# A change to a kernel

A Trainium2 kernel in raw Bass. Each change is traced through the code before it is run; then its result is given, and at the end why.

## The inputs

From the reference program:

~~~python
D_MODEL = 1024
BATCH = 1
SEQ = 512
DEPTH = 1
CHUNK = 64
EPS = 1e-6
NEG_INF = -1e30
CONV_CH = 512
CONV_K = 31
N_Q_HEADS = 8
N_KV_HEADS = 2
HEAD_DIM = 64
Q_GROUP = N_Q_HEADS // N_KV_HEADS
ATTN_WIDTH = N_Q_HEADS * HEAD_DIM
KV_WIDTH = N_KV_HEADS * HEAD_DIM
WINDOW = 128
WINDOW_CHUNKS = WINDOW // CHUNK
BAND = WINDOW_CHUNKS * CHUNK
N_BRANCH = 2
OFF_CONV = 0
OFF_Q = OFF_CONV + 2 * CONV_CH
OFF_K = OFF_Q + ATTN_WIDTH
OFF_V = OFF_K + KV_WIDTH
OFF_GATE = OFF_V + KV_WIDTH
IN_COLS = OFF_GATE + N_BRANCH * D_MODEL
PEER_HEADS = 8
PEER_NKEYS = 128
PEER_N = PEER_NKEYS * PEER_NKEYS
PEER_QDIM = 256
PEER_HALF = PEER_QDIM // 2
PEER_TOPK = 16
PEER_BLOCK = 128
N_MOD = 6
kernel_name = "hybrid_conv_swa_peer_block"
_drawn_inputs = setup_inputs
def setup_inputs(seed: int = 0) -> dict:
    key = jax.random.key(seed)
    ks = jax.random.split(key, 24)
    f32 = jnp.float32
    nrm = lambda k, shape, sc: jax.random.normal(k, shape, f32) * sc
    return {
        "x": nrm(ks[0], (BATCH, SEQ, D_MODEL), 1.0),
        "c": nrm(ks[1], (BATCH, D_MODEL), 1.0),
        "w_ada": nrm(ks[2], (DEPTH, D_MODEL, N_MOD * D_MODEL), D_MODEL ** -0.5),
        "b_ada": nrm(ks[3], (DEPTH, N_MOD * D_MODEL), 0.02),
        "g_norm1": 1.0 + nrm(ks[4], (DEPTH, D_MODEL), 0.02),
        "w_in": nrm(ks[5], (DEPTH, D_MODEL, IN_COLS), D_MODEL ** -0.5),
        "w_dw": nrm(ks[6], (DEPTH, CONV_K, CONV_CH), CONV_K ** -0.5),
        "b_dw": nrm(ks[7], (DEPTH, CONV_CH), 0.02),
        "ln_g": 1.0 + nrm(ks[8], (DEPTH, CONV_CH), 0.02),
        "ln_b": nrm(ks[9], (DEPTH, CONV_CH), 0.02),
        "w_conv_out": nrm(ks[10], (DEPTH, CONV_CH, D_MODEL), CONV_CH ** -0.5),
        "w_attn_out": nrm(ks[11], (DEPTH, ATTN_WIDTH, D_MODEL), ATTN_WIDTH ** -0.5),
        "attn_sinks": nrm(ks[12], (DEPTH, N_Q_HEADS), 0.5),
        "w_out": nrm(ks[13], (DEPTH, D_MODEL, D_MODEL), D_MODEL ** -0.5),
        "g_norm2": 1.0 + nrm(ks[14], (DEPTH, D_MODEL), 0.02),
        "w_pq": nrm(ks[15], (DEPTH, D_MODEL, PEER_HEADS * PEER_QDIM), D_MODEL ** -0.5),
        "sub_keys": nrm(ks[16], (DEPTH, PEER_HEADS, 2, PEER_NKEYS, PEER_HALF), PEER_HALF ** -0.5),
        "peer_u": nrm(ks[17], (DEPTH, PEER_N, D_MODEL), D_MODEL ** -0.5),
        "peer_v": nrm(ks[18], (DEPTH, PEER_N, D_MODEL), PEER_TOPK ** -0.5),
        "g_final": 1.0 + nrm(ks[19], (D_MODEL,), 0.02),
    }
def setup_inputs(seed=0):
    import zlib
    import numpy as np
    out = dict(_drawn_inputs(seed))
    spreads = {}
    factors = {'b_ada': 2.745,
     'g_norm1': 5.462,
     'b_dw': 6.081,
     'ln_g': 27.589,
     'ln_b': 27.118,
     'attn_sinks': 8.0,
     'g_norm2': 16.569,
     'g_final': 7.839}
    for name, (base, spread) in spreads.items():
        noise = np.random.default_rng([zlib.crc32(name.encode()), seed]).standard_normal(out[name].shape)
        drawn = base * np.exp(spread * noise) if base else spread * noise
        out[name] = jnp.asarray(drawn.astype(out[name].dtype))
    for name, factor in factors.items():
        out[name] = (out[name] * factor).astype(out[name].dtype)
    return out
~~~

## The kernel

This version passes the check below. Parts that the changes do not touch are left out, as marked.

~~~python
import math
import numpy as np
import concourse.bass as bass
from concourse import mybir
from contextlib import ExitStack
P = 128
D = 1024
T = 512
KT = D // P
TB = T // P
CT = 4
TAPS = 31
HEADS = 8
HD = 64
PAIRS = HEADS // 2
KEYS = 256
PH = 8
NK = 128
# ... lines 19 to 25 stand in the diff
NROWS = XTOK + SLOTS
UB = 62
VE = 124
EPS = 1e-6
DB = TB - 1
DT = DB * P
XT = NK
HT = 32
PIECES = DT // HT
PRING = 2
EVERY = 4
EARLY = XT // EVERY
GAP = 10
KEPT = 5
GPLACE = (6, 7, 0, 1, 2, 3, 6, 7, 2, 3)
GROUPS = DT // 4
SKIP = XTOK // 4
FIRST = SKIP // 8
BUILT = GROUPS - SKIP
BODY = 16
LATE = BODY - BODY // EVERY
FILLED = PIECES - FIRST
XB = FIRST * HT
ET = DT - XB
HALF = P - XB
ORDER = (0, 2, 1, 3)
GRUN = 8
TURNS = XT // BODY
# ... lines 54 to 62 left out
N_CONV = 1
# ... lines 64 to 71 left out
def build(nc, stream, wada, skT, xT, cols, rows, biasd, identd, puT, pu, pv, gmat, hsave, out):
    f32, f32r, i32, u32 = mybir.dt.float32, mybir.dt.float32r, mybir.dt.int32, mybir.dt.uint32
    ALU, ACT, AX = mybir.AluOpType, mybir.ActivationFunctionType, mybir.AxisListType
    NEG = -3.0e38
    with ExitStack() as ctx:
        def sb(name, shape, dt=f32):
            return ctx.enter_context(nc.sbuf_tensor(name, shape, dt))
        def sem(name):
            return ctx.enter_context(nc.semaphore(name))
# ... lines 81 to 85 left out
        wlo = place.enter_context(nc.sbuf_tensor("wlo", [P, 4, 2, KT, P], f32r))
        place.enter_context(nc.sbuf_tensor("under_alo", [P, 4 * D], f32))
        alo = place.enter_context(nc.sbuf_tensor("alo", [P, KT, T], f32r))
        ahi = place.enter_context(nc.sbuf_tensor("ahi", [P, KT, T], f32r))
        whi01 = place.enter_context(nc.sbuf_tensor("whi01", [P, 2, D], f32r))
        place.close()
        big = sb("big", [P, 22 * D])
# ... lines 93 to 96 left out
        low = sb("low", [P, 4 * D])
# ... lines 98 to 100 left out
        colv = sb("colv", [P, 208])
        ident = sb("ident", [P, P])
        ones = sb("ones", [P, P])
        eps = sb("eps", [P, 1])
        cond = sb("cond", [P, KT])
        mod = sb("mod", [P, 6 * KT])
        coef = sb("coef", [P, 2, KT])
        nsink = sb("nsink", [P, HEADS])
        attnT = sb("attnT", [P, PAIRS, T])
        place = ExitStack()
        wparts = place.enter_context(nc.sbuf_tensor("wparts", [P, 2, 2, D], f32r))
# ... lines 112 to 117 left out
        whi = [whi01[:, 0, :], whi01[:, 1, :], whi2[:, :], whi3[:, :]]
        ptsb = sb("ptsb", [P, 2, 4, P])
        place = ExitStack()
        graw = place.enter_context(nc.sbuf_tensor("graw", [P, 2, FILLED, GRUN, HT], f32))
        place.close()
        att = sb("att", [P, 8 * T])
        stats = sb("stats", [P, 2 * T])
        std, rstd = stats[:, 0:T], stats[:, T:2 * T]
        rowv = sb("rowv", [P, HEADS + D])
        vT = att[:, 0:T]
        vtok = att[:, 5 * T:6 * T].rearrange("p (b d) -> p b d", b=TB)
        sq = att[:, 6 * T:8 * T].rearrange("p (a t) -> p a t", a=2)
        ssb = att[:, 0:2 * T].rearrange("p (r e k) -> p r e k", r=2, e=2)
        pexp = att[:, 2 * T:4 * T].rearrange("p (r e k) -> p r e k", r=2, e=2)
        nmx = sb("nmx", [P, 2, 2])
        mx = sb("mx", [P, 2, 2])
        rs = sb("rs", [P, 2, 2])
        es = sb("es", [P, 2, 2])
# ... lines 136 to 142 stand in the diff
        zeros = sb("zeros", [P, P])
        ssum = sb("ssum", [P, TB])
        sstd = sb("sstd", [P, TB])
        srstd = sb("srstd", [P, TB])
        front = ExitStack()
        gates = front.enter_context(nc.sbuf_tensor("gates", [P, 2 * KT, T], f32))
        PADT = T + TAPS - 1
        WORK = CT * PADT + CT * T + 2 * T + PAIRS * T + T
        W = front.enter_context(nc.sbuf_tensor("work", [P, WORK], f32))
        u = W[:, 0:CT * PADT].rearrange("p (m t) -> p m t", m=CT)
        o0 = CT * PADT
        y = W[:, o0:o0 + CT * T].rearrange("p (m t) -> p m t", m=CT)
        o0 += CT * T
        sg = W[:, o0:o0 + 2 * T].rearrange("p (m t) -> p m t", m=2)
        o0 += 2 * T
        qT = W[:, o0:o0 + PAIRS * T].rearrange("p (m t) -> p m t", m=PAIRS)
        o0 += PAIRS * T
        kT = W[:, o0:o0 + T]
# ... lines 161 to 178 left out
        xs = sb("xs", [P, 2, KT, DT - XTOK], f32r)
        As = sb("As", [P, 2, 2 * ET], f32r)
        nrep = [low[:, (2 + q) * D:(3 + q) * D].rearrange("p (k c) -> p k c", k=KT) for q in range(2)]
        spread_at = big[:, 8 * D:10 * D].rearrange("p (q d) -> p q d", q=2)
        Us = sb("Us", [P, 2, 2, D], f32r)
        Vs = sb("Vs", [P, 2, 2, D], f32r)
        third = sb("third", [P, D])
# ... lines 186 to 215 left out
        eidx1 = att[:, 10 * DT:10 * DT + SLOTS].bitcast(i32)
        g2row = stats[:, :]
        early = big[:, 10 * D:10 * D + EARLY * ET].rearrange("p (n t) -> p n t", n=EARLY)
# ... lines 219 to 223 left out
        aside = att[:, 1216:1216 + (GAP - KEPT) * ET].rearrange("p (n t) -> p n t", n=GAP - KEPT)
        uraw = big[:, 0:2 * D].rearrange("p (s f) -> p s f", s=2)
        vraw = big[:, 2 * D:6 * D].rearrange("p (s a f) -> p s a f", s=2, a=2)
        row = big[:, 6 * D:10 * D].rearrange("p (s f) -> p s f", f=D)
        acc = low[:, 0:2 * D].rearrange("p (a d) -> p a d", a=2)
        acc_ext = [low[:, 2 * D:3 * D], low[:, 3 * D:4 * D], third[:, :], fourth]
        act_w = big[:, 21 * D + 2 * ET + P:21 * D + 2 * ET + P + NROWS]
        gath = [iotan[:, :], zeros[:, :], ones[:, :], big[:, 21 * D + 2 * ET:21 * D + 2 * ET + P]]
# ... lines 232 to 234 left out
        Vl = Us[:, 0, :, :]
        Al = xs[:, 0, :, :].rearrange("p k t -> p (k t)")[:, 0:2 * ET]
        def a_hi(A):
            return A[:, HALF:HALF + ET]
        gap_bank = [n if n < 2 else 6 + n % 2 for n in range(XT)]
        u_row = [row[:, q, :] for q in range(4)] + [low[:, q * D:(q + 1) * D] for q in range(4)]
        v_row = [row[:, q, :] for q in range(4)] + [big[:, (10 + q) * D:(11 + q) * D] for q in range(4)]
        gel = big[:, 21 * D:21 * D + 2 * ET].rearrange("p (s t) -> p s t", s=2)
# ... lines 243 to 281 left out
        dve_step = sem("dve_step")
# ... lines 283 to 286 left out
        merged = sem("merged")
        attn_projected, attn_merged = sem("attn_projected"), sem("attn_merged")
        sc_done, sc_ready, sc_free = sem("sc_done"), sem("sc_ready"), sem("sc_free")
        pos_ready, sel_free = sem("pos_ready"), sem("sel_free")
        pool_step = sem("pool_step")
        sm_in, sm_exp = sem("sm_in"), sem("sm_exp")
        gate_in, gate_copied, list_in = sem("gate_in"), sem("gate_copied"), sem("list_in")
        xhi_ready, xlo_ready = sem("xhi_ready"), sem("xlo_ready")
        oh_ready, oh_used, g_taken = sem("oh_ready"), sem("oh_used"), sem("g_taken")
        piece_out = [sem(f"piece_out{k}") for k in range(PRING)]
        side_done, side_free = sem("side_done"), sem("side_free")
        h_saved, h_here = [sem(f"h_saved{e}") for e in range(2)], sem("h_here")
        u_here, v_here, g_here = ([sem(f"{w}_here{e}") for e in range(2)] for w in "uvg")
        ugap_here = [sem(f"ugap_here{q}") for q in range(8)]
        early_moved, ulo_early = sem("early_moved"), sem("ulo_early")
        uhi_ready, ulo_ready, vhi_ready, vlo_ready = (sem(f"{w}_ready") for w in ("uhi", "ulo", "vhi", "vlo"))
        u_done, v_done = sem("u_done"), sem("v_done")
        gel_ready, a_ready, ahi_ready, alo_ready = (sem(f"{w}_ready") for w in ("gel", "a", "ahi", "alo"))
# ... lines 305 to 311 stand in the diff
        spread_ready, spread_done, spread_free, ext_ready, ext_here = sem("spread_ready"), sem("spread_done"), sem("spread_free"), sem("ext_ready"), sem("ext_here")
        y_sum, y_sq, y_std, y_out = sem("y_sum"), sem("y_sq"), sem("y_std"), sem("y_out")
        def pslot(k):
            return (k - FIRST) % PRING
        def stored(k):
            return 16 * sum(1 for q in range(FIRST, k) if pslot(q) == pslot(k))
        def all_stored(eng):
            for k in range(PIECES, PIECES + PRING):
# ... lines 320 to 325 stand in the diff
        @block.sync
        def _(sp):
            sp.dma_start(colv[:, :], cols).then_inc(small_here, 16)
            def load_pair(p):
                if p >= P_WOUT:
                    sp.wait_ge(pair_begun, p + 2)
                elif p >= 4:
                    sp.wait_ge(pair_begun, p - 2)
                sp.dma_start(wring[:, p % 4, :, :, :].rearrange("p a b c -> p (a b c)"), stream[p, :, :]
                             ).then_inc(w_here[p % 4], 16)
            def load_ada(i):
                c = ada_before(i)
                if c in DIRECT:
                    sp.wait_ge(ada_eaten, DIRECT.index(c) + 1)
                elif c >= 0:
                    sp.wait_ge(ada_used, taken(c))
                sp.dma_start(ada_slot(i), wada[i, :, :]).then_inc(ada_here[SLOT[i]], 16)
            sp.dma_start(hT, xT).then_inc(x_here, 16)
# ... lines 344 to 380 left out
            def load_u(n, e):
                sp.dma_start(uraw[:, e, :], puT[bass.ds(n, 1), :, :].rearrange("a p f -> (a p) f")
# ... lines 383 to 392 left out
            for j in range(BUILT):
# ... lines 394 to 412 left out
                if p == GROUPS - 5:
                    sp.wait_ge(piece_out[pslot(PIECES - 2)], stored(PIECES))
                    sp.wait_ge(g_last, 1)
                    for e in range(2):
                        sp.dma_start(vraw[:, e, :, :], pv[2 * e * P:(2 * e + 2) * P, :].rearrange("(a p) f -> p a f", p=P)
                                     ).then_inc(v_here[e], 16)
            def load_v(g, e):
                sp.wait_ge(vlo_ready, g * BODY + 2 * e + 2)
                sp.dma_start(vraw[:, e % 2, :, :],
                             pv[bass.ds((g * BODY + 2 * e) * P, 2 * P), :].rearrange("(a p) f -> p a f", p=P)
                             ).then_inc(v_here[e % 2], 16)
            def load_g(g, q, part):
                sp.wait_ge(a_ready, g * BODY + q * GRUN)
                h = slice(4 * part, min(4 * part + 4, FILLED))
                sp.dma_start(graw[:, (q + 1) % 2, h, :, :].rearrange("p h a t -> p h (a t)"),
                             gmat[FIRST:PIECES, :, bass.ds((g * BODY + q * GRUN) * HT, GRUN * HT)][h].rearrange("h p f -> p h f")
                             ).then_inc(g_here[(q + 1) % 2], 16)
            def load_turn(g, last=False, first=False):
                i = 0
                for e in range(BODY // 2):
                    if last and e == 7:
                        sp.wait_ge(a_ready, XT)
                        sp.dma_start(g2row, hsave[:, TB * D:(TB + 1) * D]).then_inc(h_here, 16)
                    if last and 2 <= e < 2 + TB:
                        sp.dma_start(h_tok[:, e - 2, :], hsave[:, (e - 2) * D:(e - 1) * D]).then_inc(h_here, 16)
                    if first and e == 2:
                        all_stored(sp)
                    if not (first and e < 2):
                        load_v(g, e)
                    if 2 <= e < 5:
                        load_g(g, 1, e - 2)
                    if e >= 5 and not last:
                        load_g(g, 2, e - 5)
                    for _ in range(1 if e % 2 else 2):
                        if not (last and i >= LATE - 2):
                            sp.wait_ge(ulo_ready, g * LATE + i + 1)
                            load_u(g * LATE + (EARLY + 2 + i), i % 2)
                        i += 1
            sp.wait_ge(ulo_early, EARLY - GAP + 1)
            load_turn(0, first=True)
            with sp.Fori(1, TURNS - 1) as g:
# ... lines 454 to 460 stand in the diff
                sp.dma_start(out[b * P:(b + 1) * P, :], yout[:, b, :]).then_inc(out_done, 16)
            sp.wait_ge(out_done, 16 * TB)
        @block.gpsimd
        def _(pool):
            nc.gpsimd.memset(ones[:, :], 1.0).then_inc(consts, 1)
            nc.gpsimd.memset(zeros[:, :], 0.0).then_inc(consts, 1)
            nc.gpsimd.memset(eps[:, :], EPS).then_inc(consts, 1)
            nc.gpsimd.memset(u[:, :, 0:TAPS - 1], 0.0).then_inc(consts, 1)
            nc.gpsimd.iota(iotan[:, :], pattern=[[1, NK]], base=0, channel_multiplier=0,
                           allow_small_or_imprecise_dtypes=True).then_inc(consts, 1)
            for k in range(KT):
                pool.wait_ge(xhi_ready, k + 1)
                nc.gpsimd.tensor_tensor(xs[:, 1, k, :], nT[:, k, P + XTOK:T], xs[:, 0, k, :].bitcast(f32), ALU.subtract
                                        ).then_inc(xlo_ready, 1)
            nc.gpsimd.sem_inc(sel_free, 1)
            STEPS = 9
            def select_half(h, e, half, done):
                n = [half * 5]
                def pstep(ins):
# ... lines 480 to 482 left out
                    nc.gpsimd.sem_inc(pool_turn, 1)
                dst = (isel, jsel)[half]
                x = hot[:, half]
                pstep(nc.gpsimd.tensor_tensor(x, x, vidf[e][:, :, half, :].unsqueeze(2)
                                              .broadcast_to([P, TB, TOPK, TOPK]), ALU.mult))
                for w in (8, 4, 2):
                    pstep(nc.gpsimd.tensor_tensor(x[:, :, :, 0:w], x[:, :, :, 0:w], x[:, :, :, w:2 * w],
                                                  ALU.add))
                i = nc.gpsimd.tensor_tensor(dst[:, :, bass.ds(h, 1), :].rearrange("p b a k -> p b (a k)"),
                                            x[:, :, :, 0], x[:, :, :, 1], ALU.add)
                if half == 0:
                    pstep(i)
                else:
                    i.then_inc(sel_free, 1)
            def select(h, e, done):
                pool.wait_ge(pos_ready, h + 1)
                select_half(h, e, 0, done)
                select_half(h, e, 1, done)
            with pool.Fori(0, PH // 2 - 1) as h2:
# ... lines 502 to 524 stand in the diff
                for q in range(NEXT):
                    for h in range(PH):
                        nc.gpsimd.dma_start(dst[h * EXT:(h + 1) * EXT, q * TOPK:(q + 1) * TOPK],
                                            src[q * EXT:(q + 1) * EXT, h * TOPK:(h + 1) * TOPK]).then_inc(ext_here, 16)
# ... lines 529 to 540 stand in the diff
                if n >= BANKS:
                    pe.wait_ge(bank_free[n % BANKS], n // BANKS)
                return ps[:, n % BANKS, :]
            def column_sum(o, sq0, k, count):
                pe.wait_ge(sq_ready, sq0 + k + 1)
                mm = nc.tensor.matmul(o, ones[:, :], sq[:, (sq0 + k) % 2, :], start=(k == 0), stop=(k == count - 1))
                mm.then_inc(sq_used if k < count - 1 else tile_done, 1)
            def column_sums(n, sq0, count):
                o = bank(n)
                for k in range(count):
                    column_sum(o, sq0, k, count)
            def mod_column(q, c):
                if q < 2:
                    m = c // CT * KT + q * CT + c % CT
                    return MOD[q][:, m:m + 1]
                return (MOD2 if q == 2 else MOD3 if q < 5 else MOD5)[:, q * KT + c:q * KT + c + 1]
            def eat(i):
                q, k = divmod(i, KT)
# ... lines 559 to 577 left out
            def three(o, j, k, begins=False):
                hi, lo = his(j)[:, k * P:(k + 1) * P], wlo[:, j // 2 % 4, j % 2, k, :]
                for w, a in ((hi, ahi), (hi, alo), (lo, ahi)):
                    mm = nc.tensor.matmul(o, w, a[:, k, :], start=(k == 0 and w is hi and a is ahi),
                                          stop=(k == KT - 1 and w is lo))
                    if begins and w is hi and a is ahi:
# ... lines 584 to 596 left out
            first = [bank(N_CONV + j) for j in range(4)]
            def first_tiles(p, k):
                pe.wait_ge(n1lo_ready, k + 1)
                for j in (2 * p, 2 * p + 1):
                    mm = three(first[j], j, k, begins=(j == 0 and k == 0 or j == 2 and k == CT))
# ... lines 602 to 707 left out
            for d in range(KT):
                pe.wait_ge(wout_lo, d + 1)
                o = bank(N_WOUT + d)
                for k in range(KT):
                    if d == 0:
                        pe.wait_ge(merged_lo, k + 1)
                    hi, lo = (wparts[:, d % 2, w, k * P:(k + 1) * P] for w in range(2))
                    for a, b in ((hi, 0), (hi, 1), (lo, 0)):
                        mm = nc.tensor.matmul(o, a, mparts[:, b, k, :], start=(k == 0 and a is hi and b == 0),
                                              stop=(k == KT - 1 and a is lo))
                        if d % 2 == 0 and k == 0 and a is hi and b == 0:
# ... lines 719 to 770 left out
            def hidden(n, e, early=False):
                if not early:
# ... lines 773 to 776 left out
                for k in range(KT):
                    hi, lo = (Us[:, e, w, k * P:(k + 1) * P] for w in range(2))
                    for a, b in ((hi, 0), (hi, 1), (lo, 0)):
                        mm = nc.tensor.matmul(ps[:, 6 + e, 0:ET], a, xs[:, b, k, :],
                                              start=(k == 0 and a is hi and b == 0), stop=(k == KT - 1 and a is lo))
                mm.then_inc(u_done, 1)
            def hidden_gap(n):
                pe.wait_ge(ugap_here[GPLACE[n]], 16 * GPLACE[:n + 1].count(GPLACE[n]))
                pe.wait_ge(gel_ready, n + 1)
                mm = product(ps[:, gap_bank[n], 0:ET], lambda k: ugap[n][:, k * P:(k + 1) * P],
# ... lines 787 to 818 left out
            nc.tensor.sem_inc(oh_used, 12)
# ... lines 820 to 828 left out
                    if rest_after(n) == i:
                        hidden(n, n % 2, True)
            def output_block(o, b, a_parts, v_parts, last=False, opens=False):
                if b == 0:
                    both = a_parts[:, 0:P]
                    pairs = ((both, 0), (both, 1))
                else:
                    hi, lo = (a_parts[:, c + b * P:c + (b + 1) * P] for c in (0, ET - HALF))
                    pairs = ((hi, 0), (hi, 1), (lo, 0))
                for i, (a, w) in enumerate(pairs):
                    for half in range(2):
                        mm = nc.tensor.matmul(ps[:, 2 * b + half, :], a, v_parts[:, w, half * T:(half + 1) * T],
                                              start=(opens and i == 0), stop=(last and i == len(pairs) - 1))
                return mm
            def fold_halves(src, part, begins=False, ends=False):
                for half in range(2):
                    mm = nc.tensor.matmul(ps[:, 6 + half, :], part, src[:, half * T:(half + 1) * T],
# ... lines 846 to 864 stand in the diff
                        pe.wait_ge(unfolded_ready, 1)
                        fold_halves(unfolded, fold, ends=True).then_inc(folded, 1)
            def dense_turn(g, last=False, first=False):
                for d in range(BODY):
                    nxt = d + 1
                    if nxt % EVERY != EVERY - 1 and not (last and nxt == BODY):
                        i = nxt - nxt // EVERY
                        hidden(g * LATE + (EARLY + i), i % 2)
                    if last and d == BODY - 2:
                        pe.wait_ge(gel_ready, XT + 2)
                        pe.wait_ge(row_used, NROWS + XTOK)
                        for q in range(NEXT):
                            fold_halves(acc_ext[q], gath[q], begins=(q == 0))
                    if last and d >= BODY - 2:
                        if d == BODY - 1:
                            last_two()
                    else:
                        output(g * BODY + d, d % 2, first and d == 0)
            hidden(EARLY, 0, True)
            pe.wait_ge(g_taken, BUILT + 4)
            dense_turn(0, first=True)
            with pe.Fori(1, TURNS - 1) as g:
# ... lines 887 to 889 left out
        def _(act):
# ... lines 891 to 938 left out
            for j in range(2 * P_GATE):
# ... lines 940 to 947 left out
                else:
# ... lines 949 to 952 left out
                    if c == 0:
                        act.wait_ge(bank_free[n % BANKS], n // BANKS + 1)
                        nc.scalar.sem_inc(vt_ready, 1)
# ... lines 956 to 1050 left out
            nc.scalar.sem_inc(sc_ready, 1)
            nc.scalar.sem_inc(sc_free, 2)
            for e in range(2):
                nc.scalar.sem_inc(h_saved[e], 16)
# ... lines 1055 to 1058 left out
            def two_heads(h2, last=False):
                h = h2 * 2
                for e in range(2):
# ... lines 1062 to 1074 left out
                    act.dma_start(hsave[:, bass.ds((h + e) * T, T)], n_tok[:, e * T:(e + 1) * T]).then_inc(h_saved[e], 16)
            with act.Fori(0, PH // 2 - 1) as h2:
                two_heads(h2)
            act.wait_ge(xlo_ready, KT)
            nc.scalar.sem_inc(u_done, 2)
            nc.scalar.sem_inc(gel_ready, 2)
            nc.scalar.sem_inc(uhi_ready, GAP)
            for e in range(2):
                nc.scalar.sem_inc(u_here[e], 16 * ((GAP + 1 - e) // 2))
# ... lines 1084 to 1094 left out
            def gelu_early(n):
                act.wait_ge(u_done, n + 1 + 2)
                f(aside[:, n - KEPT, :] if KEPT <= n < GAP else early[:, n, :], ps[:, gap_bank[n], 0:ET], ACT.Gelu
# ... lines 1098 to 1119 left out
            nc.scalar.sem_inc(g_taken, 4)
            for j in range(BUILT):
# ... lines 1122 to 1128 left out
                f(piece[:, pslot(k), :, i % 8 * 4:i % 8 * 4 + 4].rearrange("p i t -> p t i"),
                  ps[:, c, :].rearrange("p (t i) -> p t i", t=4), ACT.Copy).then_inc(g_taken, 1)
                if i == GROUPS - 9:
                    act.wait_ge(g_taken, j + 1 + 4)
                    f(graw[:, 1, FILLED - 2, :, :], piece[:, pslot(PIECES - 2), 0:GRUN, :], ACT.Copy).then_inc(g_last, 1)
                if j == 3:
                    act.wait_ge(idx_ready, 2)
                    act.wait_ge(gate_copied, 2)
                    for q in range(2):
                        f(n_exts[q], spread_at[:, q, :], ACT.Copy).then_inc(ext_ready, 1)
                if j == 2:
                    act.wait_ge(gel_ready, GAP + 2)
                    f(early[:, KEPT:GAP, :], aside, ACT.Copy).then_inc(early_moved, 1)
                for n in range(GAP, EARLY):
                    if rest_after(n) == j:
                        gelu_early(n)
                        if n >= GAP + 1:
                            round_u(n + 1, (n + 1) % 2, (n + 1) // 2)
# ... lines 1147 to 1153 stand in the diff
            def deviation(i, b):
                act.wait_ge(y_sum, i + 1)
                f(acc[:, 1, :], yout[:, b, :], ACT.Square, accum_out=ssum[:, b:b + 1]).then_inc(y_sq, 1)
                act.wait_ge(y_sq, i + 1)
                f(sstd[:, b:b + 1], ssum[:, b:b + 1], ACT.Sqrt, bias=eps[:, 0:1], scale=1.0 / D).then_inc(y_std, 1)
            def dense_turn(g, last=False, weigh=False):
                for d in range(BODY):
                    o = g * BODY + d
                    nxt = d + 1
                    if nxt % EVERY != EVERY - 1 and not (last and nxt == BODY):
                        i = nxt - nxt // EVERY
                        round_u(g * LATE + (EARLY + i), i % 2, g * (LATE // 2) + (EARLY + i) // 2)
                    if d % EVERY != EVERY - 1:
# ... lines 1167 to 1173 stand in the diff
                        act.wait_ge(u_done, XT + 2)
                    else:
                        act.wait_ge(v_done, o + 1)
                    f(Vl[:, 0, :] if last and d == BODY - 1 else Vs[:, d % 2, 0, :], vraw[:, d // 2 % 2, d % 2, :], ACT.Copy).then_inc(vhi_ready, 1)
                    if d % EVERY == EVERY - 1:
                        act_t = early[:, bass.ds(g * (BODY // EVERY) + d // EVERY, 1), :].rearrange("p a t -> p (a t)")
                    else:
                        act_t = gel[:, (d - d // EVERY) % 2, :]
                    act.wait_ge(a_ready, o + (1 + 8))
                    f(a_hi(Al if last and d == BODY - 1 else As[:, d % 2, :]), act_t, ACT.Copy).then_inc(ahi_ready, 1)
                    if weigh and d == UB % BODY:
                        act.wait_ge(row_used, NROWS)
                        f(dots[:, :], dots[:, :], ACT.Gelu).then_inc(gelu_ready, 1)
            with act.Fori(0, UB // BODY) as g:
                dense_turn(g)
            dense_turn(UB // BODY, weigh=True)
            with act.Fori(UB // BODY + 1, TURNS - 1) as g:
                dense_turn(g)
            dense_turn(TURNS - 1, True)
            act.wait_ge(row_used, 2 * NROWS)
            act.wait_ge(v_done, XT + 1)
# ... lines 1195 to 1198 left out
        def _(dve):
# ... lines 1200 to 1221 left out
            def chunk(i):
# ... lines 1223 to 1231 left out
                else:
                    op.then_inc(macc_ready, 1)
                    dve.wait_ge(macc_ready, q + 1)
                    v.sem_inc(ada_used, 1)
            def n1_rest(k):
                dve.wait_ge(n1_ready, k + 1)
                v.tensor_tensor(alo[:, k, :], nT[:, k, :], ahi[:, k, :].bitcast(f32), ALU.subtract).then_inc(n1lo_ready, 1)
            def w_rest(j):
                dve.wait_ge(whi_ready, j + 1)
                v.tensor_tensor(wlo[:, j // 2 % 4, j % 2, :, :].rearrange("p k c -> p (k c)"),
                                wring[:, j // 2 % 4, j % 2, :, :].rearrange("p k c -> p (k c)"),
                                his(j).bitcast(f32), ALU.subtract).then_inc(wlo_ready, 1)
# ... lines 1244 to 1310 left out
            for k in range(CT, KT):
# ... lines 1312 to 1314 left out
                v.tensor_tensor(alo[:, k, :], nT[:, k, :], ahi[:, k, :].bitcast(f32), ALU.subtract).then_inc(n1lo_ready, 1)
# ... lines 1316 to 1332 left out
            for a in range(TB * PAIRS):
# ... lines 1334 to 1345 left out
                step(v.tensor_reduce(mx[:, a % 2, :], ssb[:, a % 2, :, c0:KEYS], axis=AX.X, op=ALU.max))
# ... lines 1347 to 1379 left out
            for m in range(CT):
                v.tensor_tensor(y[:, m, :], y[:, m, :], rstd, ALU.subtract).then_inc(yc_ready, 1)
# ... lines 1382 to 1398 left out
            def merged_rest(d):
                dve.wait_ge(merged_hi, d + 1)
                v.tensor_tensor(mparts[:, 1, d, :], gates[:, d, :], mparts[:, 0, d, :].bitcast(f32), ALU.subtract
                                ).then_inc(merged_lo, 1)
            def wout_rest(d):
                dve.wait_ge(wout_hi, d + 1)
                v.tensor_tensor(wparts[:, d % 2, 1, :], wring[:, (P_WOUT + d // 2) % 4, d % 2, :, :].rearrange("p k c -> p (k c)"),
                                wparts[:, d % 2, 0, :].bitcast(f32), ALU.subtract).then_inc(wout_lo, 1)
# ... lines 1407 to 1465 left out
            def hsettled(h, lag=0):
                dve.wait_ge(dve_step, h * STEPS + base + (per[0] - lag))
                v.sem_inc(dve_turn, 1)
# ... lines 1469 to 1482 left out
            def two_heads(h2, last=False):
                h = h2 * 2
                per[0] = 0
                for e in range(2):
# ... lines 1487 to 1533 left out
                    hstep(v.tensor_copy(bests[:, :, bass.ds(h + e, 1), :].rearrange("p b a k -> p b (a k)"),
# ... lines 1535 to 1541 left out
                    if not final:
                        dve.wait_ge(sc_ready, h + e + 3)
                        v.sem_inc(dve_turn, 1)
# ... lines 1545 to 1561 left out
            with dve.Fori(0, PH // 2 - 1) as h2:
# ... lines 1563 to 1565 left out
            v.tensor_tensor(gw, bests, bests[:, :, :, 0:1].broadcast_to([P, TB, PH, TOPK]), ALU.subtract
# ... lines 1567 to 1575 left out
            step(v.tensor_reduce(gsum[:, :], gv, axis=AX.X, op=ALU.add))
# ... lines 1577 to 1583 left out
            for half, dst in ((1, jsel), (0, isel)):
                v.tensor_reduce(dst[:, :, PH - 1, :], hot[:, half], axis=AX.X, op=ALU.add).then_inc(list_in, 1)
            dve.wait_ge(list_in, 2)
            v.scalar_tensor_tensor(eidx[:, XTOK:NROWS], isel[:, 0, :, :].rearrange("p h k -> p (h k)"), float(NK),
# ... lines 1588 to 1593 left out
            v.tensor_copy(act_w[:, XTOK:NROWS], gw[:, 0, :, :].rearrange("p h k -> p (h k)")).then_inc(gate_copied, 1)
# ... lines 1595 to 1598 left out
            def rest_early(n):
                dve.wait_ge(uhi_ready, n + 1)
                v.tensor_tensor(Us[:, n % 2, 1, :], uraw[:, n % 2, :], Us[:, n % 2, 0, :].bitcast(f32), ALU.subtract
# ... lines 1602 to 1614 left out
                mm.then_inc(oh_ready, 1)
                for n in range(GAP, EARLY):
                    if rest_after(n) == j:
                        rest_early(n)
            rest_early(EARLY)
            dve.wait_ge(g_last, 2)
            def rest_u(n, e):
                dve.wait_ge(uhi_ready, n + 1)
                v.tensor_tensor(Us[:, e, 1, :], uraw[:, e, :], Us[:, e, 0, :].bitcast(f32), ALU.subtract
                                ).then_inc(ulo_ready, 1)
            def weigh(g, d):
                o, a = g * BODY + d, d % 2
                if d % EVERY == EVERY - 1:
                    act_t = early[:, bass.ds(g * (BODY // EVERY) + d // EVERY, 1), :].rearrange("p a t -> p (a t)")
                else:
                    i = d - d // EVERY
                    dve.wait_ge(gel_ready, g * LATE + (EARLY + i + 1 + 2))
                    act_t = gel[:, i % 2, :]
# ... lines 1633 to 1646 stand in the diff
                if r == 0:
                    dve.wait_ge(ext_ready, NEXT)
                row_wait(r)
                v.tensor_tensor_reduce(out=u_row[r % ROWBUF], in0=u_row[r % ROWBUF],
# ... lines 1651 to 1656 stand in the diff
                    step(v.memset(gath[q], 0.0))
                settled()
                for q in range(NEXT):
                    step(v.tensor_reduce(gath[q][:, q * EXT:(q + 1) * EXT], ident[:, :].rearrange("p (h t) -> p t h", h=PH),
                                         axis=AX.X, op=ALU.add))
                settled()
                step(v.tensor_tensor(fold[:, XB:P], ident[:, XB:P], ident[:, 0:HALF], ALU.add))
                settled()
                step(v.memset(fold[:, 0:XB], 0.0))
                dve.wait_ge(gelu_ready, 1)
                dve.wait_ge(ext_here, 16 * 2 * PH * NEXT)
                step(v.tensor_tensor(act_w[:, :], act_w[:, :], dots[:, :], ALU.mult))
                settled()
            def add_row(r):
                row_wait(NROWS + r)
                src, w = v_row[r % ROWBUF], act_w[:, r:r + 1]
                if r < XTOK and r % EXT == 0:
                    i = v.tensor_scalar(acc_ext[r // EXT], src, w, None, ALU.mult)
                elif r < XTOK:
                    dve.wait_ge(row_used, NROWS + r)
                    i = v.scalar_tensor_tensor(acc_ext[r // EXT], src, w, acc_ext[r // EXT], ALU.mult, ALU.add)
                else:
                    dve.wait_ge(row_used, NROWS + r - 1)
                    i = v.scalar_tensor_tensor(acc[:, r % 2, :], src, w, acc[:, r % 2, :], ALU.mult, ALU.add)
                i.then_inc(row_used, 1)
            def residual(b):
                if b == 1:
                    dve.wait_ge(folded, 1)
                elif b > 1:
                    dve.wait_ge(v_done, XT + b)
                banks = 6 if b == 1 else 2 * b - 2
                src = acc[:, 0, :] if b == 0 else ps[:, banks:banks + 2, :].rearrange("p h d -> p (h d)")
                if b == 0:
                    settled()
                step(v.tensor_tensor(yout[:, b, :], src, g2row, ALU.mult))
                settled()
                v.tensor_tensor(yout[:, b, :], yout[:, b, :], h_tok[:, b, :], ALU.add).then_inc(y_sum, 1)
            def norm(i):
                b = ORDER[i]
                dve.wait_ge(y_std, i + 1)
                step(v.reciprocal(srstd[:, b:b + 1], sstd[:, b:b + 1]))
                settled()
                v.scalar_tensor_tensor(yout[:, b, :], yout[:, b, :], srstd[:, b:b + 1], gfin, ALU.mult, ALU.mult
                                       ).then_inc(y_out, 1)
            for g in range(TURNS):
                for d in range(BODY):
                    o, nxt = g * BODY + d, d + 1
                    if nxt % EVERY != EVERY - 1 and o + 1 < XT:
# ... lines 1705 to 1718 stand in the diff
                        dve.wait_ge(h_here, 16 * (TB + 1))
            residual(ORDER[0])
            residual(ORDER[1])
            norm(0)
            for i in range(2, TB):
                residual(ORDER[i])
                norm(i - 1)
            norm(TB - 1)
def slope_bias():
    slopes = (2.0 ** (-8.0 * np.arange(1, HEADS + 1) / HEADS)).astype(np.float32)
    q = np.arange(P)[:, None] + P
    k = np.arange(KEYS)[None, :]
    chunk = k // HD - q // HD
    seen = (chunk == 0) | (chunk == -1)
    dist = np.abs(q - k).astype(np.float32)
    order = [m + PAIRS * e for m in range(PAIRS) for e in range(2)]
    return np.stack([np.where(seen, -slopes[h] * dist, np.float32(-1e30)) for h in order], 1).astype(np.float32)
def tiles(w):
    n = w.shape[1] // P
    return w.reshape(-1, P, n, P).transpose(2, 1, 0, 3).reshape(n, P, -1)
def kernel(x, c, w_ada, b_ada, g_norm1, w_in, w_dw, b_dw, ln_g, ln_b, w_conv_out, w_attn_out, attn_sinks, w_out,
# ... lines 1740 to 1743 left out
    A = np.asarray
    w_in = A(w_in)[0]
    pair = [m + PAIRS * e for m in range(PAIRS) for e in range(2)]
    w_q = w_in[:, 1024:1536].reshape(D, HEADS, HD)[:, pair].reshape(D, -1)
    w_ao = A(w_attn_out)[0].reshape(HEADS, HD, D)[pair].reshape(-1, D)
    conv = tiles(w_in[:, 0:1024])[[0, 4, 1, 5, 2, 6, 3, 7]]
    qkv = tiles(np.concatenate([w_in[:, 1664:1792], w_in[:, 1536:1664], w_q], 1))
    stream = np.concatenate([conv, qkv, tiles(w_in[:, 1792:3840]), tiles(np.concatenate([A(w_conv_out)[0], w_ao])),
                             tiles(A(w_out)[0]), tiles(A(w_pq)[0])])
    stream = np.ascontiguousarray(stream.reshape(STREAM, 2, P, -1).transpose(0, 2, 1, 3).reshape(STREAM, P, -1))
    col = lambda a: A(a).reshape(-1, P).T
    cols = np.concatenate([col(b_ada), col(g_norm1), col(g_norm2), col(b_dw), col(ln_g), col(ln_b),
                           A(w_dw)[0].T.reshape(CT, P, TAPS).transpose(1, 0, 2).reshape(P, -1), col(c)], 1)
    rows = np.broadcast_to(np.concatenate([A(attn_sinks)[0][pair], A(g_final)])[None], (P, HEADS + D))
    hidden_order = ([n for n in range(XT) if n % EVERY == EVERY - 1] + [n for n in range(XT) if n % EVERY != EVERY - 1])
    ada = A(w_ada)[0].reshape(KT, P, MODS, 2, D // 2)
    ada = np.concatenate([ada[:, :, 0:2].transpose(3, 0, 1, 2, 4).reshape(2 * KT, P, D),
                          ada[:, :, 2:].transpose(2, 0, 1, 3, 4).reshape(-1, P, D)])
    arrays = {
        "stream": stream, "wada": ada,
        "skT": A(sub_keys)[0].reshape(2 * PH, NK, P).transpose(2, 0, 1),
        "xT": A(x)[0].T.reshape(KT, P, T).transpose(1, 0, 2),
        "cols": cols, "rows": rows, "biasd": slope_bias(), "identd": np.eye(P, dtype=np.float32),
        "puT": tiles(A(peer_u)[0].T)[hidden_order],
        "pu": A(peer_u)[0], "pv": A(peer_v)[0],
# ... lines 1769 to 1778 left out
~~~

## The check

Each version is built for the chip and then run in the instruction-level simulator with its race detector on. The run must end, and the outputs must be finite and agree with the reference within bounds. A version can fail by a data race, a semaphore race, a deadlock, NaN or inf, wrong values, a read of memory that it has not written, or a refusal by the build. The simulator fills memory that was never written with NaN and refuses most reads of bytes that still belong to an earlier tile. The race detector takes semaphore waits and drains, with what follows from them, as order. Queue order serves between TensorE's matmuls and transposes, except in the row-tile case below; on another engine it does not order a compute instruction's write after an earlier compute instruction's read, whatever the distance. It also counts as data races, when nothing orders them, two engines on one PSUM bank and 32-partition quadrant, reads included; two matmuls from different row tiles of one tiling mode into one bank and quadrant; and two Pool instructions in which different Q7 cores both read or both write the same 16 partitions, the cores being counted from each operand's start partition. A wait on an engine's compute instruction covers its earlier compute instructions. Most reads of SBUF or PSUM bytes last written under another tensor's name are refused, padding included.

## Change 1, to the kernel above

~~~diff
--- before.py
+++ after.py
@@ -19,7 +19,6 @@
 TOPK = 16
 SLOTS = PH * TOPK
 ROWBUF = 8
-DOTS = 8
 EXT = 16
 NEXT = 4
 XTOK = EXT * NEXT
@@ -136,7 +135,6 @@
         den = sb("den", [P, 2, 2])
         rden = sb("rden", [P, 2, 2])
         dots = colv[:, 0:NROWS]
-        islot = sb("islot", [P, 2, DOTS], i32)
         eidx = sb("eidx", [P, NROWS], i32)
         gsum = sb("gsum", [P, TB * PH])
         iotan = sb("iotan", [P, NK])
@@ -305,7 +303,7 @@
         idx_ready, g2_saved = sem("idx_ready"), sem("g2_saved")
         unfolded_ready, folded = sem("unfolded_ready"), sem("folded")
         g_last = sem("g_last")
-        slot_copied, pool_turn = sem("slot_copied"), sem("pool_turn")
+        pool_turn = sem("pool_turn")
         row_here = [sem(f"row_here{b}") for b in range(ROWBUF)]
         row_used = sem("row_used")
         gelu_ready = sem("gelu_ready")
@@ -320,6 +318,12 @@
                 eng.wait_ge(piece_out[pslot(k)], stored(k))
         def rest_after(n):
             return (n - GAP) * BUILT // (EARLY + 1 - GAP) + 1
+        def dots_by(o):
+            return NROWS * min(max(o - 1, 0), UB - 2) // (UB - 2)
+        def adds_by(o):
+            return NROWS * min(max(o - UB + 1, 0), VE - UB) // (VE - UB)
+        def taken_by(o):
+            return dots_by(o) + adds_by(o)
         def freed(eng, n):
             eng.wait_ge(bank_free[n % BANKS], n // BANKS + 1)
         block = ctx.enter_context(nc.Block())
@@ -454,7 +458,7 @@
                 load_turn(g)
             for e in range(2):
                 sp.wait_ge(h_saved[e], 16 * (TB + 1))
-            sp.wait_ge(alo_ready, EVERY * (-(-8 * D // ET)) + 3)
+            sp.wait_ge(alo_ready, 2 * (EVERY * (-(-8 * D // ET)) + 3))
             load_turn(TURNS - 1, True)
             for i, b in enumerate(ORDER):
                 sp.wait_ge(y_out, i + 1)
@@ -502,23 +506,26 @@
                 for e in range(2):
                     select(h2 * 2 + e, e, h2 * (2 * STEPS) + e * STEPS)
             select(PH - 2, 0, (PH - 2) * STEPS)
-            def fetch(table, places, it, r0, first=False):
-                for half in range(2):
-                    if not first or half:
-                        pool.wait_ge(row_used, it * (2 * DOTS) + (r0 + half * DOTS - ROWBUF + 1))
-                    nc.gpsimd.tensor_copy(islot[:, half, :], eidx[:, bass.ds(it * (2 * DOTS) + half * DOTS, DOTS)]
-                                          ).then_inc(slot_copied, 1)
-                    pool.wait_ge(slot_copied, it * 2 + (r0 // DOTS + half + 1))
-                    nc.gpsimd.sem_inc(pool_turn, 1)
-                    for s in range(DOTS):
-                        r = half * DOTS + s
-                        if s and not (first and r < ROWBUF):
-                            pool.wait_ge(row_used, it * (2 * DOTS) + (r0 + r - ROWBUF + 1))
-                            nc.gpsimd.sem_inc(pool_turn, 1)
-                        nc.gpsimd.indirect_dma_start(
-                            out=places[r % ROWBUF], out_offset=None, in_=table,
-                            in_offset=bass.IndirectOffsetOnAxis(ap=islot[:, half, s:s + 1], axis=0)
-                            ).then_inc(row_here[r % ROWBUF], 16)
+            def fetch(r):
+                if r >= ROWBUF:
+                    pool.wait_ge(row_used, r - ROWBUF + 1)
+                if r == NROWS:
+                    pool.wait_ge(alo_ready, 2 * (EVERY * (-(-4 * D // ET)) + 3))
+                table, places, c = (pu, u_row, r) if r < NROWS else (pv, v_row, r - NROWS)
+                nc.gpsimd.indirect_dma_start(
+                    out=places[c % ROWBUF], out_offset=None, in_=table,
+                    in_offset=bass.IndirectOffsetOnAxis(ap=eidx[:, c:c + 1], axis=0)
+                    ).then_inc(row_here[r % ROWBUF], 16)
+            def rest_a(o):
+                A = As[:, o % 2, :] if o < XT - 1 else Al
+                if o % EVERY == EVERY - 1:
+                    act_t = early[:, o // EVERY, :]
+                else:
+                    act_t = gel[:, (o - o // EVERY) % 2, :]
+                hi = a_hi(A).bitcast(f32)
+                pool.wait_ge(ahi_ready, o + 1)
+                nc.gpsimd.tensor_tensor(A[:, 0:HALF], act_t[:, 0:HALF], hi[:, 0:HALF], ALU.subtract).then_inc(alo_ready, 1)
+                nc.gpsimd.tensor_tensor(A[:, HALF + ET:2 * ET], act_t[:, HALF:ET], hi[:, HALF:ET], ALU.subtract).then_inc(alo_ready, 1)
             for copied, ready, count, src, dst in ((0, gate_copied, 2, gate1, act_w),
                                                    (1, idx_ready, 2, eidx1, eidx)):
                 pool.wait_ge(ready, count)
@@ -529,12 +536,14 @@
             pool.wait_ge(ext_here, 16 * 2 * PH * NEXT)
             all_stored(pool)
             pool.wait_ge(g_last, 2)
-            fetch(pu, u_row, 0, 0, True)
-            with pool.Fori(1, NROWS // (2 * DOTS)) as it:
-                fetch(pu, u_row, it, 0)
-            pool.wait_ge(alo_ready, EVERY * (-(-4 * D // ET)) + 3)
-            with pool.Fori(0, NROWS // (2 * DOTS)) as it:
-                fetch(pv, v_row, it, NROWS)
+            for r in range(ROWBUF):
+                fetch(r)
+            r = ROWBUF
+            for o in range(XT):
+                rest_a(o)
+                while r < 2 * NROWS and r - ROWBUF < taken_by(o):
+                    fetch(r)
+                    r += 1
         @block.tensor
         def _(pe):
             def bank(n):
@@ -846,19 +855,19 @@
                                           start=begins, stop=ends)
                 return mm
             def output(o, e, opens=False):
-                pe.wait_ge(alo_ready, o + (1 + 3))
+                pe.wait_ge(alo_ready, o * 2 + 2 * (1 + 3))
                 pe.wait_ge(vlo_ready, o + (1 + 4))
                 for b in range(DB):
                     mm = output_block(o, b, As[:, e, :], Vs[:, e, :, :], False, opens)
                 mm.then_inc(v_done, 1)
             def last_two():
                 o = XT - 2
-                pe.wait_ge(alo_ready, o + (1 + 3))
+                pe.wait_ge(alo_ready, o * 2 + 2 * (1 + 3))
                 pe.wait_ge(vlo_ready, o + (1 + 4))
                 for b in range(DB):
                     output_block(o, b, As[:, 0, :], Vs[:, 0, :, :])
                     if b == 0:
-                        pe.wait_ge(alo_ready, o + (2 + 3))
+                        pe.wait_ge(alo_ready, o * 2 + 2 * (2 + 3))
                         pe.wait_ge(vlo_ready, o + (2 + 4))
                     output_block(o + 1, b, Al, Vl, True).then_inc(v_done, 1)
                     if b == 1:
@@ -1147,7 +1156,7 @@
             act.wait_ge(g_taken, BUILT + 4)
             f(graw[:, 1, FILLED - 1, :, :], piece[:, pslot(PIECES - 1), 0:GRUN, :], ACT.Copy).then_inc(g_last, 1)
             nc.scalar.sem_inc(ulo_ready, 1)
-            nc.scalar.sem_inc(alo_ready, 3)
+            nc.scalar.sem_inc(alo_ready, 6)
             nc.scalar.sem_inc(v_done, 2)
             nc.scalar.sem_inc(vlo_ready, 4)
             nc.scalar.sem_inc(a_ready, 8)
@@ -1167,7 +1176,7 @@
                         i = d - d // EVERY
                         act.wait_ge(u_done, g * LATE + (EARLY + i + 1 + 2))
                         before = 3 if d % EVERY < 2 else 2
-                        act.wait_ge(alo_ready, o + (1 + 3 - before))
+                        act.wait_ge(alo_ready, o * 2 + 2 * (1 + 3 - before))
                         f(gel[:, i % 2, :], ps[:, 6 + i % 2, 0:ET], ACT.Gelu).then_inc(gel_ready, 1)
                     act.wait_ge(v_here[d // 2 % 2], g * (BODY * 4) + (d // 4 + 1) * 16)
                     if last and d == BODY - 1:
@@ -1633,14 +1642,10 @@
                 dve.wait_ge(g_here[(d // GRUN + 1) % 2], g * 48 + (16 if d < GRUN else 48))
                 ga = act_t.rearrange("p (h t) -> p h t", h=FILLED)
                 v.tensor_tensor(ga, ga, graw[:, (d // GRUN + 1) % 2, :, d % GRUN, :], ALU.mult).then_inc(a_ready, 1)
-                A, V = (As[:, a, :], Vs[:, a, :, :]) if o < XT - 1 else (Al, Vl)
+                V = Vs[:, a, :, :] if o < XT - 1 else Vl
                 dve.wait_ge(vhi_ready, o + 1)
                 v.tensor_tensor(V[:, 1, :], vraw[:, d // 2 % 2, d % 2, :], V[:, 0, :].bitcast(f32), ALU.subtract
                                 ).then_inc(vlo_ready, 1)
-                dve.wait_ge(ahi_ready, o + 1)
-                hi = a_hi(A).bitcast(f32)
-                v.tensor_tensor(A[:, 0:HALF], act_t[:, 0:HALF], hi[:, 0:HALF], ALU.subtract)
-                v.tensor_tensor(A[:, HALF + ET:2 * ET], act_t[:, HALF:ET], hi[:, HALF:ET], ALU.subtract).then_inc(alo_ready, 1)
             def row_wait(r):
                 dve.wait_ge(row_here[r % ROWBUF], 16 * (r // ROWBUF + 1))
             def dot(r):
@@ -1651,6 +1656,7 @@
                                        in1=n_exts[r // EXT] if r < XTOK else n_tok, scale=1.0, scalar=0.0,
                                        op0=ALU.mult, op1=ALU.add, accum_out=dots[:, r:r + 1]).then_inc(row_used, 1)
             def row_weights():
+                dve.wait_ge(row_used, NROWS)
                 step(v.memset(acc[:, 0, :], 0.0))
                 step(v.memset(acc[:, 1, :], 0.0))
                 for q in range(NEXT):
@@ -1705,14 +1711,12 @@
                         i = nxt - nxt // EVERY
                         rest_u(g * LATE + (EARLY + i), i % 2)
                     weigh(g, d)
-                    if 2 <= o < UB:
-                        for r in range(NROWS * (o - 2) // (UB - 2), NROWS * (o - 1) // (UB - 2)):
-                            dot(r)
+                    for r in range(dots_by(o - 1), dots_by(o)):
+                        dot(r)
                     if o == UB:
                         row_weights()
-                    if UB <= o < VE:
-                        for r in range(NROWS * (o - UB) // (VE - UB), NROWS * (o - UB + 1) // (VE - UB)):
-                            add_row(r)
+                    for r in range(adds_by(o - 1), adds_by(o)):
+                        add_row(r)
                     if o == XT - 3:
                         dve.wait_ge(row_used, 2 * NROWS)
                         step(v.tensor_tensor(acc[:, 0, :], acc[:, 0, :], acc[:, 1, :], ALU.add))
~~~

### Trace

1. The hunks, in order.
- `DOTS`, `islot` and `slot_copied` are removed.
- New helpers `dots_by`, `adds_by`, `taken_by`.
- Sync: the `alo_ready` wait before the last `load_turn` is doubled.
- Pool: `fetch(r)` is unrolled and reads its index from `eidx` directly. New `rest_a(o)` writes the low parts of `As`/`Al`, reads `early`/`gel` and `a_hi(A)`, waits on `ahi_ready`, and increments `alo_ready` twice.
- Pool main loop: 8 fetches, then `rest_a(o)` interleaved with `fetch(r)`.
- PE `output` and `last_two`, the ACT seed (3 to 6) and the ACT `gel` wait: `alo_ready` counts doubled.
- DVE `weigh`: the two low-part subtractions and their `ahi_ready` wait are removed.
- DVE `row_weights`: new `dve.wait_ge(row_used, NROWS)`.
- DVE main loop: ranges from `dots_by` and `adds_by`.

2. Constants. XTOK=64, SLOTS=128, NROWS=192, DT=384, GROUPS=96, SKIP=16, FIRST=2, XB=64, ET=320, HALF=64, XT=128, UB=62, VE=124.

3. DVE ranges. `dots_by(o)=192*min(max(o-1,0),60)//60`. At o=2 the range is 0..3, as in the old `192*0//60` to `192*1//60`. At o=61 it is 188..192, and for o≥62 it is empty. `adds_by(62)=192//62=3`, `adds_by(123)=192`, empty afterwards. The ranges equal the old ones.

4. `alo_ready` counts. After `rest_a(o)` the value is 6+2(o+1)=2o+8. `output(o)` waits 2o+8. `last_two` with o=126 waits 260 and then 262, the final value 6+256. All these waits are even, so each lands on the second instruction of a pair. The sync wait: ceil(8192/320)=26, old 107, new 214=2·103+8. `early[:,25]` is read at o=103, so this matches. The pool wait at r=192: ceil(4096/320)=13, 2·55=110=2·51+8, and `early[:,12]` is read at o=51. `fetch(192)` is issued when 184<`taken_by(o)`; `dots_by(58)`=182 and `dots_by(59)`=185, so it follows `rest_a(59)` and the wait can be met.

5. Deadlock between pool and DVE? After `rest_a(o)` the pool issues every r<`taken_by(o)`+8, each waiting `row_used`≥r-7≤`taken_by(o)`. The DVE reaches that count within step o. In step o the DVE needs rows below `taken_by(o)`, at most `taken_by(o-1)`+4, all issued before `rest_a(o)`. `rest_a(o)` needs `ahi_ready` o+1, which needs `a_ready` o+9, given by `weigh(o)`. `weigh(o)` needs `gel_ready`, whose ACT wait 2o+8-2·before is `rest_a(o-3)` or `rest_a(o-2)`. Every dependency points backwards, so no cycle forms. At o=123 `taken_by`=384, and r has reached 383 by then. The new wait `row_used`≥192 at o=62 follows dot 191 at o=61.

6. Slots. `places[c % 8]` and `row_here[r % 8]` agree because 192%8=0. `row_wait(r)` expects 16(r//8+1). The next DMA on that slot, r+8, waits `row_used`≥r+1, which the DVE gives only after `row_wait(r)`. One DMA is in flight per semaphore.

7. Index operand. `eidx[:, c]` was read by the pool copy and is now read by the DMA. Columns 0:64 come from the DMAs counted by `ext_here`≥16·2·8·4. Columns 64:192 come from the DVE under `idx_ready`≥2. Both waits are printed before `fetch(0)`, and the name and the i32 type are unchanged.

8. Writes into `As` by the pool against PE reads. `rest_a(o)` overwrites slot o%2, last read by `output(o-2)`. ACT waits `v_done`≥o+1 in step o; with seed 2 that means outputs 0..o-2 are finished. ACT then increments `ahi_ready` to o+1, and the pool waits on that. For o=127 `Al` lies over `xs`, and ACT's `u_done`≥XT+2 precedes the same increment. The read of `act_t` follows the DVE multiply through `a_ready`, then `ahi_ready`. These are ordered.

9. Reuse of `gel`. Slot (o-o//4)%2: o=0→0, 1→1, 2→0, 4→1, 5→0. The write at o=2 waits 2·2+4=8, `rest_a(0)`. At o=4 it waits 8+2=10, `rest_a(1)`. At o=5 it waits 12, `rest_a(2)`. Each is the last reader of that slot. For general o, o-o//4 equals the DVE's g·12+i in parity, since 12 is even.

10. Waits lost from the DVE. `dve.wait_ge(ahi_ready, o+1)` told the DVE about ACT's progress and `v_done`. `vhi_ready` o+1 remains and is incremented after the same `v_done` wait, so `Vs` stays covered. In step o+1 `vhi_ready` o+2 covers ACT's copy o, and `gel_ready` carries the pool's reads. `dot` and `add_row` touch rows, `dots`, `acc` and `act_w`, not `gel` or `As`. `acc_ext` over `low` and `gath` are written after `row_used`≥192 or `row_wait`. At the end `early` and `h_tok` reuse rests on the sync wait of step 4; the definitions of `h_tok` and `yout` are left out.

11. Neighbours on the pool: the pair in `rest_a`. Both start at partition 0 and span 128 partitions, so core k handles partitions 16k..16k+15 in both. The first writes `A[:, 0:64]` and reads `hi[0:64]`=A[64:128]. The second writes `A[:, 384:640]` and reads A[128:384]. The columns are disjoint. `rest_a(o+2)` rewrites the same bytes after `output(o)`, which waited on the pair. The Trainium skill, GPSIMD Engine Reference, warns of a Pool instruction that reads partitions a different core wrote in the preceding Pool instruction, which is not the case here.

12. Semaphore race on `alo_ready`? Incrementers are ACT's seed of 6 and the pool. The pool's first increment follows `ahi_ready`≥1, which ACT raises after the seed. Waits at or below 6 (o=0: 2, o=1: 4, o=2: 8) can be met by the seed alone for the first two. The pool's own wait at 110 is met by its own increments. The removed `pool_turn` increments separated successive `row_used` waits; `select_half` still uses `pool_turn`, and the printed lines show no waiter on it. Each new `row_used` wait is followed by a DMA issue.

13. Operand legality. All `rest_a` operands are SBUF, with no PSUM. The output is f32r from a GpSimd subtract with f32 inputs, the form of the printed `nc.gpsimd.tensor_tensor(xs[:, 1, k, :], ...)`. Widths: 64/64/64 and 256/256/256. `early` indices are static Python integers, 0..31 with EARLY=32.

14. Same-engine DVE order in `row_weights`. `memset(acc)` overwrites `low[:, 0:2D]`, which is `u_row[4:6]`, written by dots 188 and 189. The new wait `row_used`≥192 orders these memsets after all dots, a role formerly played by the `ahi_ready` wait, since ACT's step 62 waits `row_used`≥192 only after its increment at o=62; the explicit wait settles it either way. `dots` is read after `gelu_ready`.

15. Weighing. Counts double consistently, the pool schedule has no cycle, and slots and shapes match. The riskiest new access is the pool's write of `As`/`Al` and read of `gel`, closed by `pool.wait_ge(ahi_ready, o + 1)` and `act.wait_ge(alo_ready, o * 2 + 2 * (1 + 3 - before))`. A remaining risk is an order at the kernel's end that relied on the removed DVE wait; `residual` waits `folded` and `v_done`, which follow `alo_ready` 262 on PE. The version is expected to pass.

Verdict before the run: it passes the check (chance of passing: 75 in 100).

### Result

The version passed the check.

## Why change 1 passed

A near version failed with a data race:

~~~text
RaceCondition: Single-core race (core 0)
WRITE(low) without proper synchronization with prior op WRITE(low) which is DVE instruction #1988, but this WRITE is only synchronized with DVE instructions through #1986.
Prior Instruction I-12516 : DVE TENSOR_TENSOR_REDUCE wait:S[row_here4]>=384 out=[dt.float32@low_set:[[4096, 128], [1, 1024]], dt.float32@colv_set+188:[[208, 128], [1, 1]]] in=[dt.float32@low_set:[[4096, 128], [1, 1024]], dt.float32@ptsb_set:[[1024, 128], [1, 1024]], 0, 1] isa_opcode=174 verify=True op_name=TENSOR_TENSOR_REDUCE rd1_en=True subdim=0 shape=CustomDveShape.TTSS imm2=0.0 row=1 perf_max=0 stateful=False 
[cut]
~~~

From that version to this one:

~~~diff
--- before.py
+++ after.py
@@ -1657,4 +1657,5 @@
                                        op0=ALU.mult, op1=ALU.add, accum_out=dots[:, r:r + 1]).then_inc(row_used, 1)
             def row_weights():
+                dve.wait_ge(row_used, NROWS)
                 step(v.memset(acc[:, 0, :], 0.0))
                 step(v.memset(acc[:, 1, :], 0.0))
~~~

The weak spot is `row_weights`. `acc` is `low[:, 0:2 * D]`, and `u_row[4]` and `u_row[5]` are the same bytes. `dot(188)` and `dot(189)` write them at o=61, and the memsets overwrite them at o=62. The check's rule decides the case: outside TensorE, only waits and drains, with what follows from them, count as order between an engine's compute instructions, not position in a queue.

The near version's message names the earlier write: a `TENSOR_TENSOR_REDUCE` into `low` with accumulator `colv_set+188` and wait `row_here4>=384` (188 % 8 = 4; 16·(23+1) = 384). That is `dot(188)`. The later write is cut off; it is likely `v.memset(acc[:, 0, :], 0.0)`.

These memsets also stand in the passing kernel. There `weigh` at o=62 had `dve.wait_ge(ahi_ready, o + 1)` before its last two subtractions. ACT gives that count after `act.wait_ge(a_ready, o + (1 + 8))`, which the DVE's own multiply in `weigh` at o=62 meets, and that multiply stands behind the dots of o=61. A wait on an engine's compute instruction covers its earlier compute instructions, so this chain ordered the memsets after dots 188 to 191. The change moved that wait to the pool. The `vhi_ready` wait that remains at o=62 reaches back, through ACT's `a_ready` wait of step 61, only to the multiply of `weigh` at o=61. That multiply comes two DVE instructions before `dot(188)`, which fits the message's #1986 and #1988.

After the change, `dve.wait_ge(row_used, NROWS)` covers all 192 dots, since each increments `row_used`. The simulator pass settles nothing about the chip.

The trace in hindsight. Step 14 decided it: it tied `acc` to `u_row[4:6]`, named dots 188 and 189, and closed on the new wait, matching the message.

Step 14 is right that the `ahi_ready` wait formerly played this role, but false in its reason, "since ACT's step 62 waits `row_used`≥192 only after its increment": a wait after the increment adds nothing to it. The cover came from ACT's `a_ready`≥71 wait before the increment, met by the DVE's multiply behind the dots. Step 10, which lists what the removed wait told the DVE, missed that it also covered the DVE's own earlier instructions.

Step 15 ranked the pool's `As`/`gel` accesses riskiest; the near run points at `low`.

Step 10 rested on the left-out definitions of `h_tok` and `yout`. The pass settles that doubt and the end-of-kernel doubt of step 15, for the checker.

To carry over. When work and its waits move off an engine, list the buffers that alias on that engine (here `acc` over `u_row[4:6]`) and find a wait or an explicit drain that covers the last reads and writes under one role before the first write under the next.
